# A change to a kernel

A Trainium2 kernel in raw Bass. Each change is traced through the code before it is run; then its result is given, and at the end why.

## The inputs

From the reference program:

~~~python
D_MODEL = 1024
BATCH = 1
SEQ = 512
DEPTH = 1
DEC_BATCH = 8
DEC_SEQ = 8
PAST_LEN = 2048
PAGE_SIZE = 128
HEAD_DIM = 64
MIX_WIDTH = D_MODEL
A_WIDTH = MIX_WIDTH // 2
B_WIDTH = MIX_WIDTH - A_WIDTH
A_HEADS = A_WIDTH // HEAD_DIM
B_HEADS = B_WIDTH // (2 * HEAD_DIM)
B_VDIM = 2 * HEAD_DIM
DILATIONS = ((128, 1), (512, 4), (2048, 16))
WINDOW_MAX = 2048
BAND_BLOCK = 128
D_FF = ((8 * D_MODEL // 3 + 127) // 128) * 128
ROPE_THETA = 10000.0
LN_EPS = 1e-5
RMS_EPS = 1e-5
DEEPNORM_ALPHA = (2.0 * DEPTH) ** 0.25
DEEPNORM_BETA = (8.0 * DEPTH) ** -0.25
FFN_RES = 0.5
N_ADA = 9
QKV_SPLITS = (A_WIDTH, 2 * A_WIDTH, 3 * A_WIDTH,
              3 * A_WIDTH + 2 * B_HEADS * HEAD_DIM,
              3 * A_WIDTH + 4 * B_HEADS * HEAD_DIM)
QKV_WIDTH = 3 * A_WIDTH + 4 * B_HEADS * HEAD_DIM + B_HEADS * B_VDIM
kernel_name = "hybrid_dilated_diff_attn_decoder_step"
_drawn_inputs = setup_inputs
def setup_inputs(seed: int = 0) -> dict:
    key = jax.random.key(seed)
    ks = jax.random.split(key, 24)
    f32 = jnp.float32
    n_pages = PAST_LEN // PAGE_SIZE
    n_pool = (DEC_BATCH * n_pages * 5) // 4
    w_buf = min(WINDOW_MAX, PAST_LEN)
    def nrm(k, shape, scale=1.0):
        return jax.random.normal(k, shape, f32) * scale
    perm = jax.random.permutation(ks[8], n_pool)
    page_table = perm[: DEC_BATCH * n_pages].reshape(DEC_BATCH, n_pages).astype(jnp.int32)
    return {
        "x_prompt": nrm(ks[0], (BATCH, SEQ, D_MODEL)),
        "x_sample": nrm(ks[1], (DEC_BATCH, DEC_SEQ, D_MODEL)),
        "c_prompt": nrm(ks[2], (BATCH, D_MODEL)),
        "c_sample": nrm(ks[3], (DEC_BATCH, D_MODEL)),
        "cache_win_k": nrm(ks[4], (DEPTH, DEC_BATCH, w_buf, A_HEADS, HEAD_DIM)),
        "cache_win_v": nrm(ks[5], (DEPTH, DEC_BATCH, w_buf, A_HEADS, HEAD_DIM)),
        "cache_diff_k": nrm(ks[6], (DEPTH, n_pool, PAGE_SIZE, B_HEADS, 2, HEAD_DIM)),
        "cache_diff_v": nrm(ks[7], (DEPTH, n_pool, PAGE_SIZE, B_HEADS, B_VDIM)),
        "page_table": page_table,
        "ln_g": 1.0 + nrm(ks[9], (DEPTH, 3, D_MODEL), 0.02),
        "ln_b": nrm(ks[10], (DEPTH, 3, D_MODEL), 0.02),
        "w_ada": nrm(ks[11], (DEPTH, D_MODEL, N_ADA * D_MODEL), D_MODEL ** -0.5),
        "b_ada": nrm(ks[12], (DEPTH, N_ADA * D_MODEL), 0.02),
        "ffn1_w_in": nrm(ks[13], (DEPTH, D_MODEL, 2 * D_FF), D_MODEL ** -0.5),
        "ffn1_w_out": nrm(ks[14], (DEPTH, D_FF, D_MODEL), DEEPNORM_BETA * D_FF ** -0.5),
        "ffn2_w_in": nrm(ks[15], (DEPTH, D_MODEL, 2 * D_FF), D_MODEL ** -0.5),
        "ffn2_w_out": nrm(ks[16], (DEPTH, D_FF, D_MODEL), DEEPNORM_BETA * D_FF ** -0.5),
        "w_qkv": nrm(ks[17], (DEPTH, D_MODEL, QKV_WIDTH), D_MODEL ** -0.5),
        "w_o": nrm(ks[18], (DEPTH, MIX_WIDTH, D_MODEL), DEEPNORM_BETA * MIX_WIDTH ** -0.5),
        "diff_lambda": nrm(ks[19], (DEPTH, 4, HEAD_DIM), 0.1),
        "subln_g": 1.0 + nrm(ks[20], (DEPTH, B_VDIM), 0.02),
    }
def setup_inputs(seed=0):
    import zlib
    import numpy as np
    out = dict(_drawn_inputs(seed))
    spreads = {}
    factors = {'diff_lambda': 3.619, 'subln_g': 29.619, 'cache_win_k': 3.828, 'cache_win_v': 3.541}
    for name, (base, spread) in spreads.items():
        noise = np.random.default_rng([zlib.crc32(name.encode()), seed]).standard_normal(out[name].shape)
        drawn = base * np.exp(spread * noise) if base else spread * noise
        out[name] = __import__('jax').numpy.asarray(drawn.astype(out[name].dtype))
    for name, factor in factors.items():
        out[name] = (out[name] * factor).astype(out[name].dtype)
    return out
~~~

## The kernel

This version passes the check below. Parts that the changes do not touch are left out, as marked.

~~~python
import math
from contextlib import ExitStack
import concourse.bass as bass
import numpy as np
from concourse import mybir
F32 = mybir.dt.float32
F32R = mybir.dt.float32r
I32 = mybir.dt.int32
ALU = mybir.AluOpType
ACT = mybir.ActivationFunctionType
AX_X = mybir.AxisListType.X
ds = bass.ds
P = 128
D = 1024
DB = D // P
NPR = 512
PT_ = NPR // P
NB = 8
NS = 8
# ... lines 20 to 25 stand in the diff
NC_ = 1 + NB
NM = 9
MODS_AHEAD = 2
MODS_WITHIN = NM - MODS_AHEAD
QW = 512
E = 64
# ... lines 32 to 40 left out
WCH = HB * P
# ... lines 42 to 80 left out
def build(nc, x_prompt, x_sample, c_prompt, c_sample, win_k, win_v, diff_k, diff_v, page_table, ln_g, ln_b,
# ... lines 82 to 84 left out
    with ExitStack() as ctx:
        sems = {}
        def sem(name):
            if name not in sems:
                sems[name] = ctx.enter_context(nc.semaphore(name))
            return sems[name]
        at = [nc.sbuf_base + (-nc.sbuf_base) % 64]
        def place(name, shape, dt=F32, offset=None):
            size = int(np.prod(shape[1:])) * 4
            where = at[0] if offset is None else offset
            if offset is None:
                at[0] += (size + 63) // 64 * 64
            assert where + size <= nc.sbuf_usable_end, name
            return nc.alloc_sbuf_tensor_at(name, shape, dt, offset=where), where + (size + 63) // 64 * 64
        ident, _ = place("ident", [P, P])
        one_d, _ = place("one_d", [P, P])
        one_v, _ = place("one_v", [P, P])
        modT, _ = place("modT", [P, NM, DB, NC_])
        colT, _ = place("colT", [P, 128])
# ... lines 104 to 109 stand in the diff
        w32, o = place("w32", [P, 2, WCH])
        wreg.append(o)
        whi, o = place("whi", [P, 2, WCH], F32R)
        wreg.append(o)
        wlo, treg = place("wlo", [P, 2, WCH], F32R)
        tmp, _ = place("tmp", [P, 4, T])
# ... lines 116 to 121 stand in the diff
        AHALF = DB // 2 * D * 4
        hslots, lslots = freg + FB * T * 4 - 2 * AHALF, fend - 2 * AHALF
        xtok, o = place("xtok", [P, PT_, D], offset=freg)
        cT, o = place("cT", [P, DB, 32], offset=o)
        assert o <= hslots
        wada = [place(f"wada{n}", [P, DB // 2, D], offset=(hslots, lslots)[n // 2] + n % 2 * AHALF)[0] for n in range(4)]
        xstok, o = place("xstok", [NSM, D], offset=freg + FB * T * 4)
        modrow, o = place("modrow", [P, 256], offset=max(o, freg + (FB + MODS_WITHIN) * T * 4))
        assert o <= lslots and freg + MODS_WITHIN * T * 4 <= freg + PT_ * D * 4
        ctok, o = place("ctok", [NC_, D], offset=hreg)
# ... lines 132 to 160 left out
        assert o <= hreg
        S = (S0, S1)
        PTp0, o = place("PTp0", [P, PT_, NPR], offset=wreg[0])
        VH0, o = place("VH0", [P, PT_, P], offset=o)
        assert o <= wreg[1]
        PP, o = place("PP", [P, 4, NPR], offset=wreg[1])
        QP, o = place("QP", [P, 2, 2, P], offset=o)
        assert o <= wreg[2]
# ... lines 169 to 174 stand in the diff
        ps = ctx.enter_context(nc.psum_tensor("ps", [P, 8, 512], F32))
        block = ctx.enter_context(nc.Block())
        def pairs(eng, n, body, tail=0, head=1):
            for s in range(2 * head):
                body(s, s % 2)
            with eng.Fori(head, n // 2 - tail) as i:
                body(2 * i, 0)
                body(2 * i + 1, 1)
            for s in range(n - 2 * tail, n):
                body(s, s % 2)
        class Weights:
            def __init__(self, name, chunks, width, before, run=0):
                self.chunks, self.width, self.before, self.base = chunks, width, before, run * chunks
                self.landed = [sem(f"{name}_landed{slot}") for slot in range(2)]
                self.hi, self.lo, self.used = sem(name + "_hi"), sem(name + "_lo"), sem(name + "_used")
# ... lines 190 to 195 left out
        def load_chunk(ph, c, slot, src, nk):
            if not (isinstance(c, int) and c < 2):
                nc.sync.wait_ge(ph.lo, ph.base + c - 1)
            elif ph.before:
                nc.sync.wait_ge(ph.before.lo, ph.before.base + ph.before.chunks - 1 + c)
            dst = w32[:, slot, 0:ph.width].rearrange("p (k n) -> p k n", k=nk)
            nc.sync.dma_start(dst, src).then_inc(ph.landed[slot], 16)
        def split_hi(ph, c, slot):
            n = c // 2 * 16 if isinstance(c, int) else (c - slot) * 8
            nc.scalar.wait_ge(ph.landed[slot], 8 * ph.base + n + 16)
            if not (isinstance(c, int) and c < 2):
                nc.scalar.wait_ge(ph.used, ph.base + c - 1)
            elif ph.before:
                nc.scalar.wait_ge(ph.before.used, ph.before.base + ph.before.chunks - 1 + c)
            w = ph.width
            nc.scalar.activation(whi[:, slot, 0:w], w32[:, slot, 0:w], ACT.Copy).then_inc(ph.hi, 1)
        def split_lo(ph, c, slot):
            nc.vector.wait_ge(ph.hi, ph.base + c + 1)
# ... lines 214 to 224 stand in the diff
                wl = wlo[:, slot, k * P:(k + 1) * P]
                for n, (w, x) in enumerate(((wh, xhi), (wh, xlo), (wl, xhi))):
                    for h in range(2):
                        m = pe.matmul(ps[:, banks + h, 0:TH], w, x[:, kk, h * TH:(h + 1) * TH],
                                      start=(kk == 0 and n == 0), stop=(kk == kall - 1 and n == 2))
            m.then_inc(ph.used, 1)
        def fuse_affine(st):
            eng = nc.gpsimd
            a, b = modT[:, 3 * st + 1, :, :], modT[:, 3 * st, :, :]
            wide = lambda c: colT[:, c + (st - 1) * DB:c + st * DB].unsqueeze(2).to_broadcast([P, DB, NC_])
            eng.tensor_tensor(fuse[:], a, wide(96), ALU.mult).then_inc(sem("fused"), 1)
            eng.wait_ge(sem("fused"), 3 * st - 2)
# ... lines 237 to 254 stand in the diff
                eng.scalar_tensor_tensor(out=tmp[:, d % 2, 0:NPR], in0=xT[:, d, 0:NPR], scalar=modT[:, 3 * st + 1, d, 0:1],
                                         in1=hhi[:, d, 0:NPR].bitcast(F32), op0=ALU.mult,
                                         op1=ALU.subtract).then_inc(sem("step_rest"), 1)
                if d == 3:
                    eng.wait_ge(sem("step_shi"), st + 1)
                    eng.tensor_tensor(hlo[:, :, NPR:T], tmp[:, 2, 0:DB * NSM].rearrange("p (d s) -> p d s", s=NSM),
                                      hhi[:, :, NPR:T].bitcast(F32), ALU.subtract).then_inc(sem("step_slo"), 1)
        def modulate_scalar(st):
            eng = nc.scalar
            def lower(d):
                eng.wait_ge(sem("step_rest"), st * DB + d + 1)
                eng.activation(hlo[:, d, 0:NPR], tmp[:, d % 2, 0:NPR], ACT.Identity, bias=modT[:, 3 * st, d, 0:1],
                               scale=1.0).then_inc(sem("step_hlo"), 1)
# ... lines 268 to 271 left out
            for d in range(DB):
                if st > 0:
                    eng.wait_ge(sem("step_nrm"), (st - 1) * DB + d + 1)
                else:
                    eng.wait_ge(sem("x_copied"), d + 1)
                eng.activation(hhi[:, d, 0:NPR], xT[:, d, 0:NPR], ACT.Identity, bias=modT[:, 3 * st, d, 0:1],
                               scale=modT[:, 3 * st + 1, d, 0:1]).then_inc(sem("step_hhi"), 1)
# ... lines 279 to 285 left out
        def modulate_pool(st):
# ... lines 287 to 290 left out
            else:
                eng.wait_ge(sem("step_snrm"), st)
            hs = tmp[:, 2, 0:DB * NSM].rearrange("p (d b s) -> p d b s", b=NB, s=NS)
            xs = xT[:, :, NPR:T].rearrange("p d (b s) -> p d b s", s=NS)
            wide = lambda i: modT[:, i, :, 1:NC_].unsqueeze(3).to_broadcast([P, DB, NB, NS])
            eng.tensor_tensor(hs, xs, wide(3 * st + 1), ALU.mult).then_inc(sem("step_sh"), 1)
            eng.wait_ge(sem("step_sh"), 2 * st + 1)
            eng.tensor_tensor(hs, hs, wide(3 * st), ALU.add).then_inc(sem("step_sh"), 1)
            eng.wait_ge(sem("step_sh"), 2 * st + 2)
            eng.wait_ge(sem("step_rest"), st * DB + DB)
            for d in range(DB):
# ... lines 302 to 340 stand in the diff
                                         op0=ALU.mult, op1=ALU.add)
                eng.scalar_tensor_tensor(out=xT[:, d, TH:NPR], in0=ps[:, b + 1, 0:NPR - TH], scalar=gate,
                                         in1=xT[:, d, TH:NPR], op0=ALU.mult, op1=ALU.add)
                if d >= 1:
                    eng.wait_ge(sem("step_res"), st * DB + d)
                gs = tmp[:, 2, 0:NSM].rearrange("p (b s) -> p b s", s=NS)
                eng.tensor_tensor(gs, ps[:, b + 1, NPR - TH:TH].rearrange("p (b s) -> p b s", s=NS),
                                  modT[:, i_gate, d, 1:NC_].unsqueeze(2).to_broadcast([P, NB, NS]),
                                  ALU.mult).then_inc(sem("step_gs"), 1)
                eng.wait_ge(sem("step_gs"), st * DB + d + 1)
                eng.tensor_tensor(xT[:, d, NPR:T], xT[:, d, NPR:T], tmp[:, 2, 0:NSM],
                                  ALU.add).then_inc(sem("step_res"), 1)
                if n_half == 2 and 2 * d + 3 < n:
# ... lines 354 to 413 stand in the diff
        def ffn_in_scalar(st, ffn, ph):
            eng = nc.scalar
            def body(j, par):
                last = isinstance(j, int) and j == FB - 1
                if not last:
                    split_hi(ph, 2 * j + 2, 0)
                eng.wait_ge(ph.used, ph.base + 2 * j + 1)
                if not (isinstance(j, int) and j < 2):
                    eng.wait_ge(sem("ffn_mul"), ffn * FB + j - 1)
                eng.activation(tmp[:, par, :].rearrange("p (h t) -> p h t", h=2), ps[:, 0:2, 0:TH],
                               ACT.Silu).then_inc(sem("ffn_silu"), 1)
                if not last:
                    split_hi(ph, 2 * j + 3, 1)
                if ffn == 0 and isinstance(j, int) and j < MODS_WITHIN:
                    ada_row(MODS_AHEAD + j)
                eng.wait_ge(sem("ffn_mul"), ffn * FB + j + 1)
                eng.activation(ffhi[:, ds(j, 1), :].rearrange("p a t -> p (a t)"), tmp[:, 2 + par, :],
                               ACT.Copy).then_inc(sem("ffn_ffhi"), 1)
            pairs(eng, FB, body, tail=1, head=ADA_PAIRS if ffn == 0 else 1)
        def ffn_in_vector(st, ffn, ph):
            eng = nc.vector
            def body(j, par):
                last = isinstance(j, int) and j == FB - 1
                if not last:
                    split_lo(ph, 2 * j + 2, 0)
                eng.wait_ge(ph.used, ph.base + 2 * j + 2)
                eng.wait_ge(sem("ffn_silu"), ffn * FB + j + 1)
                if not (isinstance(j, int) and j < 2):
                    eng.wait_ge(sem("ffn_fflo"), ffn * FB + j - 1)
                half = lambda ap: ap.rearrange("p (h t) -> p h t", h=2)
                eng.tensor_tensor(half(tmp[:, 2 + par, :]), half(tmp[:, par, :]), ps[:, 2:4, 0:TH],
                                  ALU.mult).then_inc(sem("ffn_mul"), 1)
                if ffn == 0 and isinstance(j, int) and 1 <= j <= MODS_WITHIN:
                    ada_vector(MODS_AHEAD + j - 1)
                if not last:
                    split_lo(ph, 2 * j + 3, 1)
                eng.wait_ge(sem("ffn_ffhi"), ffn * FB + j + 1)
                eng.tensor_tensor(fflo[:, ds(j, 1), :].rearrange("p a t -> p (a t)"), tmp[:, 2 + par, :],
                                  ffhi[:, ds(j, 1), :].rearrange("p a t -> p (a t)").bitcast(F32),
                                  ALU.subtract).then_inc(sem("ffn_fflo"), 1)
            pairs(eng, FB, body, tail=1, head=ADA_PAIRS if ffn == 0 else 1)
        def ffn_loads(ffn, ph_in, ph_out, w_in, w_out):
# ... lines 456 to 458 left out
            def body(j, par):
                for gu in range(2):
                    load_chunk(ph_in, 2 * j + gu, gu, wi[:, :, ds(j * P + gu * FF, P)], DB)
                    if ffn == 0 and isinstance(j, int) and 1 <= j < NM - MODS_AHEAD - 1:
                        ada_load(2 * (j + MODS_AHEAD + 1) + gu)
                if ffn == 0 and isinstance(j, int) and j == 0:
                    for n in range(4):
                        ada_load(2 * MODS_AHEAD + n)
# ... lines 467 to 478 left out
        def ada_products(i, kh):
            pe = nc.tensor
            if kh == 0 and i >= 2:
                pe.wait_ge(sem("mod_row"), i - 1)
            n = 2 * i + kh
            pe.wait_ge(sem(f"ada_landed{n % 4}"), 16 * (n // 4 + 1))
            for k in range(4 * kh, 4 * kh + 4):
                for j in range(4):
                    m = pe.matmul(ps[32 * j:32 * j + 32, 4 + i % 2, 0:256], cT[:, k, :],
                                  wada[n % 4][:, k % 4, j * 256:(j + 1) * 256], start=(k == 0), stop=(k == DB - 1),
                                  tile_position=(0, 32 * j))
            m.then_inc(sem("ada_used"), 1)
# ... lines 491 to 504 left out
        def ada_vector(i):
# ... lines 506 to 510 left out
            eng.tensor_tensor(dst, src, b, ALU.add).then_inc(sem("mod_bias"), 1)
            eng.wait_ge(sem("mod_bias"), i + 1)
            a, m = {0: (0.0, 1.0), 1: (1.0, 1.0), 2: (0.0, (0.5, 1.0, 0.5)[i // 3])}[i % 3]
            eng.tensor_scalar(modT[:, i, :, :], modT[:, i, :, :], a, m, ALU.add, ALU.mult).then_inc(sem("mods"), 1)
        def start_sync():
# ... lines 516 to 523 left out
            eng.dma_start(lamb[:].rearrange("p a b -> p (a b)"),
                          diff_lambda.rearrange("l a e -> l (a e)").to_broadcast([P, 4 * E])).then_inc(sem("lam_landed"), 16)
            eng.dma_start(pages[:], page_table.rearrange("b n -> (b n)").unsqueeze(0)).then_inc(sem("pages"), 16)
            eng.dma_start(xtok[:], x_prompt.rearrange("b (t p) d -> p (b t) d", p=P)).then_inc(sem("x_landed"), 16)
            eng.dma_start(xstok[:], x_sample.rearrange("b s d -> (b s) d")).then_inc(sem("x_landed"), 16)
            for n in range(2 * MODS_AHEAD):
                ada_load(n)
        def start_pool():
            eng = nc.gpsimd
            eng.memset(cT[:], 0.0).then_inc(sem("pool_set"), 1)
# ... lines 534 to 539 stand in the diff
            pe.wait_ge(sem("csil"), 1)
            for k in range(DB):
                m = pe.transpose(ps[:, 0, k * 16:k * 16 + NC_], csil[:, k * P:(k + 1) * P], ident[0:NC_, 0:NC_])
            m.then_inc(sem("c_turned"), 1)
            pe.wait_ge(sem("rows_landed"), 64)
            pe.transpose(ps[:, 7, 0:121], rows[0:121, :], ident[0:121, 0:121]).then_inc(sem("rows_turned"), 1)
            pe.wait_ge(sem("x_landed"), 32)
            for k in range(DB):
                m = pe.transpose(ps[:, 3, k * NSM:(k + 1) * NSM], xstok[:, k * P:(k + 1) * P], ident[0:NSM, 0:NSM])
# ... lines 549 to 563 left out
        def start_scalar():
# ... lines 565 to 567 left out
            eng.wait_ge(sem("pool_set"), 1)
# ... lines 569 to 572 left out
            eng.activation(stat[:, 0:2], stat[:, 0:2], ACT.Exp).then_inc(sem("lam_exp"), 1)
            for k in range(DB):
                eng.wait_ge(sem("x_turned"), k + 1)
                eng.activation(xT[:, k, 0:NPR], ps[:, k % 3, :], ACT.Copy).then_inc(sem("x_copied"), 1)
            for i in range(MODS_AHEAD):
                ada_row(i)
        def start_vector():
# ... lines 580 to 582 left out
            eng.tensor_tensor(lamp[:], l4[:, :, 0, :], l4[:, :, 1, :], ALU.mult).then_inc(sem("lam_mul"), 1)
            eng.wait_ge(sem("lam_mul"), 1)
            eng.reduce_sum(stat[:, 0:2], lamp[:], AX_X).then_inc(sem("lam_dots"), 1)
# ... lines 586 to 589 left out
            eng.tensor_copy(xT[:, :, NPR:T], ps[:, 3, :].rearrange("p (k s) -> p k s", s=NSM)).then_inc(sem("xs_copied"), 1)
            eng.wait_ge(sem("lam_exp"), 1)
            eng.tensor_tensor(stat[:, 2:3], stat[:, 1:2], stat[:, 0:1], ALU.subtract).then_inc(sem("lam_sub"), 1)
            eng.wait_ge(sem("lam_sub"), 1)
            eng.tensor_scalar(stat[:, 3:4], stat[:, 2:3], -LAM_INIT, None, ALU.add).then_inc(sem("lam"), 1)
# ... lines 595 to 597 left out
            eng.wait_ge(sem("mods"), MODS_AHEAD)
            eng.wait_ge(sem("xs_copied"), 1)
        ROTS = (0, 1, 3, 4)
        VS = (2, 5)
# ... lines 602 to 605 left out
        def qkv_sync():
# ... lines 607 to 614 left out
            def store(g):
                op, os_ = (flat(a) for a in outs[g])
                ready = "rot" if g in ROTS else "vout"
                base = (ROTS if g in ROTS else VS).index(g) * (PT_ + 1)
                for t in range(PT_ + 1):
                    eng.wait_ge(sem(ready), (base + t + 1) * (2 if g in ROTS else 1))
# ... lines 621 to 624 left out
            for g in range(6):
                for c in range(4):
                    load_chunk(qkv, 4 * g + c, c % 2, w[:, 2 * c:2 * c + 2, g * QW:(g + 1) * QW], 2)
                if g == 0:
                    eng.wait_ge(out1.used, 2 * DB)
# ... lines 630 to 645 left out
            m.then_inc(sem("qk_turned"), 1)
        def tile_summed(eng, g, t):
            if t < PT_:
                eng.wait_ge(sem("qkv_sum"), PT_ * g + t + 1)
            else:
# ... lines 651 to 657 stand in the diff
                        slot = c % 2
                        pe.wait_ge(qkv.lo, 4 * g + c + 1)
                        if g == 0:
# ... lines 661 to 666 stand in the diff
                                    pe.wait_ge(sem("qkv_read"), ROTS.index(g0) * (PT_ + 1) + t0 + 1)
                                else:
                                    pe.wait_ge(sem("vout"), VS.index(g0) * (PT_ + 1) + t0 + 1)
                            for k in range(2):
                                kk = 2 * c + k
                                wh = whi[:, slot, k * QW:(k + 1) * QW]
                                wl = wlo[:, slot, k * QW:(k + 1) * QW]
                                for x, w, n3 in ((hhi, wh, 0), (hlo, wh, 1), (hhi, wl, 2)):
                                    m = pe.matmul(ps[0:n, qkv_bank(g, t), :], x[:, kk, t * P:t * P + n], w,
# ... lines 676 to 678 left out
                        m.then_inc(qkv.used, 1)
# ... lines 680 to 682 left out
        def qkv_scalar():
            eng = nc.scalar
            def copy_turned(g, t):
# ... lines 686 to 690 left out
                eng.activation(dst, src, ACT.Copy, scale=(SCALE if g in (0, 3) else 1.0)).then_inc(sem("qk_copied"), 1)
# ... lines 692 to 707 left out
        def qkv_vector():
            eng = nc.vector
            def rotate(g, t):
# ... lines 711 to 718 left out
                eng.tensor_tensor(half(0), src, tab(0), ALU.mult).then_inc(sem("rope_cos"), 1)
                eng.tensor_tensor(half(1), src, tab(1), ALU.mult).then_inc(sem("qkv_read"), 1)
# ... lines 721 to 798 left out
        def attend_sync():
# ... lines 800 to 803 left out
            def load(b, i, is_v):
# ... lines 805 to 815 left out
                slot = kv(2 * is_v + c % 2)
# ... lines 817 to 828 left out
            def body(b, run):
                for i in quarters(b):
                    if alive(b):
                        load(b, i, 0)
                    if isinstance(b, int) and b == 0 and i == 1:
                        eng.wait_ge(sem("qk_turned"), 4 * (PT_ + 1))
                        eng.wait_ge(sem("kept1"), 16 * (PT_ + 1))
                        eng.wait_ge(sem("kept4"), 16 * (PT_ + 1))
                        eng.dma_start(new_ab[:].rearrange("p a b c -> p (a b c)"), new_ab_d).then_inc(sem("new_masks"), 16)
                    vb, vi = back(b, i, LAG)
                    if alive(vb):
                        load(vb, vi, 1)
# ... lines 841 to 843 left out
        def attend_pool():
# ... lines 845 to 852 left out
            def body(b, run):
                pm = mixer_of(b, run)
                for i in quarters(b):
                    if not alive(b):
                        continue
                    m, c = divmod(i, 4)
                    n = QUARTERS * b + i
                    if c == 0:
                        if positive(n - 4):
                            eng.wait_ge(sem("d_sc"), n - 4)
                        for h in range(2):
                            r = slice(h * E, (h + 1) * E)
                            eng.tensor_copy(QB[r, m, :, h * NS:(h + 1) * NS],
                                            QT[r, 4 * m:4 * m + 4, ds(b * NS + NPR, NS)]).then_inc(sem("d_qb"), 1)
                        eng.wait_ge(sem("d_qb"), 4 * b + 2 * m + 2)
                    h, q = step_of(pm, i)
                    r = slice(h * E, (h + 1) * E)
                    if positive(n - 1):
                        eng.wait_ge(sem("p_score"), n - 1)
                    eng.tensor_copy(QP[r, h, q % 2, :], QT[r, ds(b, 1), q * P:(q + 1) * P].rearrange("p a t -> p (a t)")).then_inc(sem("p_query"), 1)
                    eng.wait_ge(sem("p_query"), n + 1)
                    if pm == 1 and i == 6 or pm == 0 and i in (2, 6):
                        hd = head_of(pm, b, i)
                        if positive(hd - (pm == 0)):
                            eng.wait_ge(sem("p_pv"), hd - (pm == 0))
                        if pm == 1:
                            src = V[:, 1, 0:PT_, ds(b * P - 4 * P, P)]
                        else:
                            src = V[:, 0, 0:PT_, ds(b * P + i // 4 * E, E)]
                        eng.tensor_copy(head_values(pm, i)[:, :, 0:(P if pm else E)], src).then_inc(sem("p_values"), 1)
                        eng.wait_ge(sem("p_values"), hd + 1)
            over_sequences(eng, body)
        def attend_tensor():
# ... lines 886 to 899 left out
            def scores(b, i):
# ... lines 901 to 906 left out
                for f in range(4):
                    mm = pe.matmul(ps[32 * f:32 * f + 32, 2, 0:w], QB[:, m, f, :], KC[:, f, 0:w], start=True, stop=True,
                                   tile_position=(0, 32 * f))
                mm.then_inc(sem("d_sc"), 1)
            def scores_new(b, i):
# ... lines 912 to 914 left out
                for f in range(4):
                    mm = pe.matmul(ps[32 * f:32 * f + 32, 5, 0:NSM], QB[:, m, f, :], KT[:, 4 * m + f, NPR:T], start=True, stop=True,
                                   tile_position=(0, 32 * f))
# ... lines 918 to 933 left out
            def values(b, i):
# ... lines 935 to 940 left out
                for k in range(CH[m][c]):
                    tile = tile0(m, c) + k
                    kw = keys_of(m, tile)
                    for f in range(4):
                        mm = pe.matmul(ps[32 * f:32 * f + 32, 4, 0:P], PTd[0:kw, tile, 32 * f:32 * f + 32],
                                       kv(2 + c % 2)[0:kw, k, f * P:(f + 1) * P], start=(tile == 0), stop=(tile == sum(CH[m]) - 1),
                                       tile_position=(0, 32 * f), skip_group_check=True)
                    if tile == 0:
                        for f in range(4):
                            pe.matmul(ps[32 * f:32 * f + 32, 4, 0:P], PTd[0:NSM, NPAGE, 32 * f:32 * f + 32],
                                      V[0:NSM, m, PT_, f * P:(f + 1) * P], start=False, stop=False,
                                      tile_position=(0, 32 * f), skip_group_check=True)
# ... lines 953 to 973 left out
            def prompt_values(b, i, pm):
# ... lines 975 to 981 left out
                for kt in range(PT_):
                    wv = P if pm else E
                    out = ps[:, 7, kt * P:NPR] if pm else ps[i // 4 * E:(i // 4 + 1) * E, 7, kt * P:NPR]
                    mm = pe.matmul(out, head_values(pm, i)[:, kt, 0:wv], turned(pm, i)[:, kt, kt * P:NPR], start=(kt == 0), stop=(kt == PT_ - 1),
                                   skip_group_check=True)
                mm.then_inc(sem("p_pv"), 1)
            def body(b, run):
# ... lines 989 to 1023 left out
        def attend_scalar():
# ... lines 1025 to 1064 left out
            def body(b, run):
                for i in quarters(b):
                    lb, li = back(b, i, LAG)
                    tb, ti = back(b, i, 1)
                    if alive(b):
                        evacuate(b, i, 0)
                        prompt_exp(b, i, mixer_of(b, run))
                    if alive(lb):
                        copy_weights(lb, li, False)
                    if alive(lb) and li % 4 == 0:
                        copy_weights(lb, li, True)
                    if alive(b):
                        evacuate(b, i, 2)
                    if alive(tb) and is_turn(mixer_of(tb, run), ti):
                        prompt_copy(tb, ti, mixer_of(tb, run))
                    if i % 4 == 0 and alive(tb):
                        exp(tb, ti // 4)
                    if norm_head(b, i, run, 3):
                        eng.wait_ge(sem("p_out"), b + 4)
                        eng.activation(rms, QT[:, ds(b - 1, 1), 0:NPR].rearrange("p a t -> p (a t)"), ACT.Square).then_inc(sem("r_sq"), 1)
                    if norm_head(b, i, run, 4):
                        eng.wait_ge(sem("r_mean"), b - 4)
                        eng.activation(rms, ps[:, 7, :], ACT.Sqrt, bias=stat[:, 5:6], scale=1.0).then_inc(sem("r_std"), 1)
# ... lines 1088 to 1090 left out
        def attend_vector():
# ... lines 1092 to 1110 left out
            def prompt_norm(b, i, pm):
# ... lines 1112 to 1116 left out
                own, first = PP[:, i % 4, 0:w], PP[:, (i - 1) % 4, 0:w]
# ... lines 1118 to 1129 left out
            def top(b, i):
                m, c = divmod(i, 4)
                w, o = chunk_keys(m, c), key0(m, tile0(m, c))
                bias = past_a[:, o:o + w] if m == 0 else zeros[:, 0:w]
# ... lines 1134 to 1136 left out
            def body(b, run):
# ... lines 1138 to 1281 left out
        def _(sp):
# ... lines 1283 to 1293 left out
        def _(pool):
# ... lines 1295 to 1297 left out
            pool.wait_ge(sem("step_xa"), DB)
# ... lines 1299 to 1306 left out
        def _(act):
# ... lines 1308 to 1323 left out
        def _(dve):
# ... lines 1325 to 1341 left out
        def _(pe):
# ... lines 1343 to 1377 left out
~~~

## The check

Each version is built for the chip and then run in the instruction-level simulator with its race detector on. The run must end, and the outputs must be finite and agree with the reference within bounds. A version can fail by a data race, a semaphore race, a deadlock, NaN or inf, wrong values, a read of memory that it has not written, or a refusal by the build. The simulator fills memory that was never written with NaN and refuses most reads of bytes that still belong to an earlier tile.

## Change 1, to the kernel above

~~~diff
--- before.py
+++ after.py
@@ -20,6 +20,7 @@
 NSM = NB * NS
 T = NPR + NSM
 TH = T // 2
+TQ = T // 4
 FF = 2816
 FB = FF // P
 HB = FB // 2
@@ -104,6 +105,8 @@
         stat, _ = place("stat", [P, 64])
         colA, _ = place("colA", [P, 48])
         fuse, _ = place("fuse", [P, DB, NC_])
+        one_h, _ = place("one_h", [P, P])
+        sel, _ = place("sel", [P, 4, P])
         pages, _ = place("pages", [1, NB * NPAGE], I32)
         xT, _ = place("xT", [P, DB, T])
         wreg = [at[0]]
@@ -116,6 +119,7 @@
         hreg = at[0]
         hhi, _ = place("hhi", [P, DB, T], F32R)
         hlo, hend = place("hlo", [P, DB, T], F32R)
+        sqh, _ = place("sqh", [P, DB, T], offset=hreg)
         freg = at[0]
         ffhi, _ = place("ffhi", [P, FB, T], F32R)
         fflo, fend = place("fflo", [P, FB, T], F32R)
@@ -169,6 +173,7 @@
         PTp1, o = place("PTp1", [P, PT_, NPR], offset=wreg[2])
         VH1, o = place("VH1", [P, PT_, P], offset=o)
         assert o <= treg
+        sqf, o = place("sqf", [P, DB, T], offset=freg)
         ytok, o = place("ytok", [P, PT_ + 1, D], offset=freg)
         def kv(slot):
             return kv01[:, slot] if slot < 2 else kv23[:, slot - 2]
@@ -214,11 +219,21 @@
             w = ph.width
             nc.vector.tensor_tensor(wlo[:, slot, 0:w], w32[:, slot, 0:w], whi[:, slot, 0:w].bitcast(F32),
                                     ALU.subtract).then_inc(ph.lo, 1)
-        def chunk_products(ph, slot, nk, xhi, xlo, k0, kall, banks, halves=None):
+        def block_products(ph, slot, k, xhi, xlo, kk, kall, banks, h):
+            m = None
+            wh = whi[:, slot, k * P:(k + 1) * P]
+            wl = wlo[:, slot, k * P:(k + 1) * P]
+            for n, (w, x) in enumerate(((wh, xhi), (wh, xlo), (wl, xhi))):
+                m = nc.tensor.matmul(ps[:, banks + h, 0:TH], w, x[:, kk, h * TH:(h + 1) * TH],
+                                     start=(kk == 0 and n == 0), stop=(kk == kall - 1 and n == 2))
+            return m
+        def chunk_products(ph, slot, nk, xhi, xlo, k0, kall, banks, halves=None, middle=None):
             pe = nc.tensor
             m = None
             for k in range(nk):
                 kk = k0 + k
+                if middle and k == middle[0]:
+                    middle[1]()
                 if halves:
                     pe.wait_ge(sem(halves[0]), halves[1] + kk + 1)
                 wh = whi[:, slot, k * P:(k + 1) * P]
@@ -237,18 +252,38 @@
             eng.tensor_tensor(b, b, fuse[:], ALU.add).then_inc(sem("fused"), 1)
             eng.tensor_tensor(a, a, wide(72), ALU.mult).then_inc(sem("fused"), 1)
             eng.wait_ge(sem("fused"), 3 * st)
+        def centre(st, d):
+            eng = nc.vector
+            if d == 0:
+                eng.wait_ge(sem("step_mean"), st + 1)
+                eng.wait_ge(sem("step_sq"), (st + 1) * DB)
+            eng.tensor_tensor(xT[:, d, 0:NPR], xT[:, d, 0:NPR], ps[:, 6, 0:NPR], ALU.subtract).then_inc(sem("step_cen"), 1)
+        def centre_samples(st):
+            nc.vector.tensor_tensor(xT[:, :, NPR:T], xT[:, :, NPR:T],
+                                    ps[:, 4, TQ:TQ + NSM].unsqueeze(1).to_broadcast([P, DB, NSM]),
+                                    ALU.subtract).then_inc(sem("step_scen"), 1)
+        def normalise(st, d):
+            eng = nc.vector
+            if d == 0:
+                eng.wait_ge(sem("step_bc"), st + 1)
+            eng.wait_ge(sem("step_cen"), st * DB + d + 1)
+            eng.tensor_tensor(xT[:, d, 0:NPR], xT[:, d, 0:NPR], ps[:, 7, 0:NPR], ALU.mult).then_inc(sem("step_nrm"), 1)
+        def normalise_samples(st):
+            eng = nc.vector
+            eng.wait_ge(sem("step_scen"), st + 1)
+            eng.tensor_tensor(xT[:, :, NPR:T], xT[:, :, NPR:T],
+                              ps[:, 5, TQ:TQ + NSM].unsqueeze(1).to_broadcast([P, DB, NSM]),
+                              ALU.mult).then_inc(sem("step_snrm"), 1)
         def modulate_vector(st):
             eng = nc.vector
-            def normalise(d):
-                if st > 0:
-                    eng.tensor_tensor(xT[:, d, 0:NPR], xT[:, d, 0:NPR], tmp[:, 3, 0:NPR], ALU.mult).then_inc(sem("step_nrm"), 1)
             if st > 0:
-                eng.tensor_tensor(xT[:, :, NPR:T], xT[:, :, NPR:T], tmp[:, 3, NPR:T].unsqueeze(1).to_broadcast([P, DB, NSM]),
-                                  ALU.mult).then_inc(sem("step_snrm"), 1)
-            normalise(0)
+                normalise(st - 1, 0)
+                normalise_samples(st - 1)
             for d in range(DB):
-                if d + 1 < DB:
-                    normalise(d + 1)
+                if st > 0 and d + 1 < DB:
+                    if d + 1 >= CENTRED:
+                        centre(st - 1, d + 1)
+                    normalise(st - 1, d + 1)
                 eng.wait_ge(sem("step_hhi"), st * DB + d + 1)
                 if d >= 2:
                     eng.wait_ge(sem("step_hlo"), st * DB + d - 1)
@@ -302,39 +337,92 @@
                 g = colA[:, (st - 1) * DB + d:(st - 1) * DB + d + 1] if st else ALPHA
                 b = colA[:, 24 + (st - 1) * DB + d:25 + (st - 1) * DB + d] if st else 0.0
                 eng.tensor_scalar(xT[:, d, :], xT[:, d, :], g, b, ALU.mult, ALU.add).then_inc(sem("step_xa"), 1)
+        def squares(st):
+            return sqf if st == 1 else sqh
         def project_tensor(st, ph, nk_chunk, n_half, xhi, xlo, halves=None):
             pe = nc.tensor
             kall = nk_chunk * n_half
-            def body(d, par):
-                if not (isinstance(d, int) and d < 2):
+            def quarter(j):
+                return slice(32 * j, 32 * j + 32), slice(j * TQ, (j + 1) * TQ)
+            def shift():
+                pe.wait_ge(sem("step_acc"), st * (DB - 1) + 3)
+                pe.matmul(ps[:, 6, 0:NPR], one_h[:], tmp[:, 3, 0:NPR], start=True, stop=True)
+                pe.matmul(ps[:, 4, 0:NSM], one_h[:], tmp[:, 3, NPR:T], start=True, stop=True).then_inc(sem("step_s"), 1)
+            def variance(d):
+                pe.wait_ge(sem("step_sq"), st * DB + d + 1)
+                for j in range(4):
+                    r, c = quarter(j)
+                    m = pe.matmul(ps[r, 5, 0:TQ], one_d[:, 0:32], squares(st)[:, d, c], start=(d == 0), stop=(d == DB - 1),
+                                  tile_position=(0, 32 * j))
+                m.then_inc(sem("step_var"), 1)
+            def mean_quarters(x, first):
+                for j in range(4):
+                    r, c = quarter(j)
+                    m = pe.matmul(ps[r, 4, 0:TQ], one_d[:, 0:32], x[:, c], start=first, stop=not first,
+                                  tile_position=(0, 32 * j), skip_group_check=True)
+                return m
+            def mean_wide(x, first):
+                pe.matmul(ps[:, 6, 0:NPR], one_d[:], x[:, 0:NPR], start=first, stop=not first)
+                return pe.matmul(ps[:, 4, TQ:TQ + NSM], one_d[:], x[:, NPR:T], start=False, stop=not first, skip_group_check=True)
+            for d in range(DB):
+                if d >= 2:
                     pe.wait_ge(sem("step_res"), st * DB + d - 1)
                 for hh in range(n_half):
-                    slot = hh if n_half == 2 else par
+                    slot = hh if n_half == 2 else d % 2
                     pe.wait_ge(ph.lo, ph.base + n_half * d + hh + 1)
-                    first = isinstance(d, int) and d == 0
-                    chunk_products(ph, slot, nk_chunk, xhi, xlo, hh * nk_chunk, kall, 2 * par, halves if first else None)
-            pairs(pe, DB, body)
+                    chunk_products(ph, slot, nk_chunk, xhi, xlo, hh * nk_chunk, kall, 2 * (d % 2), halves if d == 0 else None,
+                                   (5, shift) if n_half == 1 and d == 4 else None)
+                    if n_half == 2 and hh == 0 and d == 4:
+                        shift()
+                    if n_half == 2 and hh == 0 and d == 7:
+                        for v in range(6):
+                            variance(v)
+                if n_half == 1 and d == 6:
+                    for v in range(4):
+                        variance(v)
+            for v in range(6 if n_half == 2 else 4, DB - 1):
+                variance(v)
             pe.wait_ge(sem("step_acc"), (st + 1) * (DB - 1))
-            for h in range(2):
-                m = pe.matmul(ps[:, 4 + h, 0:TH], one_d[:], tmp[:, 3, h * TH:(h + 1) * TH], start=True, stop=True)
-            m.then_inc(sem("step_mean"), 1)
-            for d in range(DB):
-                pe.wait_ge(sem("step_sq"), st * DB + d + 1)
-                for h in range(2):
-                    m = pe.matmul(ps[:, 6 + h, 0:TH], one_d[:], tmp[:, d % 3, h * TH:(h + 1) * TH],
-                                  start=(d == 0), stop=(d == DB - 1))
-                m.then_inc(sem("step_var"), 1)
+            mean_quarters(tmp[:, 3, :], True)
+            mean_wide(tmp[:, 3, :], True)
+            pe.wait_ge(sem("step_res"), (st + 1) * DB)
+            mean_quarters(xT[:, DB - 1, :], False).then_inc(sem("step_mq"), 1)
+            mean_wide(xT[:, DB - 1, :], False).then_inc(sem("step_mean"), 1)
+            variance(DB - 1)
+            pe.wait_ge(sem("step_rs"), st + 1)
+            for j in range(3):
+                pe.matmul(ps[:, 7, j * TQ:(j + 1) * TQ], sel[:, j, :], tmp[:, 1, 0:TQ], start=True, stop=True)
+            pe.matmul(ps[:, 7, 3 * TQ:NPR], sel[:, 3, :], tmp[:, 1, 0:NPR - 3 * TQ], start=True, stop=True)
+            pe.matmul(ps[:, 5, TQ:TQ + NSM], sel[:, 3, :], tmp[:, 1, NPR - 3 * TQ:TQ], start=True,
+                      stop=True).then_inc(sem("step_bc"), 1)
+        CENTRED = 3
         def project_vector(st, ph, n_half, i_gate, after):
             eng = nc.vector
             n = DB * n_half
+            def shift(d):
+                eng.wait_ge(sem("step_xa"), st * DB + d + 1)
+                eng.tensor_tensor(xT[:, d, 0:NPR], xT[:, d, 0:NPR], ps[:, 6, 0:NPR], ALU.subtract).then_inc(sem("step_sub"), 1)
+            def shift_samples(d0):
+                eng.tensor_tensor(xT[:, d0:d0 + 4, NPR:T], xT[:, d0:d0 + 4, NPR:T],
+                                  ps[:, 4, 0:NSM].unsqueeze(1).to_broadcast([P, 4, NSM]),
+                                  ALU.subtract).then_inc(sem("step_sub"), 1)
             if n_half == 2:
                 split_lo(ph, 0, 0)
                 split_lo(ph, 1, 1)
             for d in range(DB):
                 if n_half == 2 and 2 * d + 2 < n:
                     split_lo(ph, 2 * d + 2, 0)
+                if d == DB - 1 and after:
+                    split_lo(after, 0, 0)
+                if d == 4:
+                    eng.wait_ge(sem("step_s"), st + 1)
+                    for later in range(4, DB):
+                        shift(later)
+                    shift_samples(4)
                 eng.wait_ge(ph.used, ph.base + n_half * (d + 1))
                 eng.wait_ge(sem("step_xa"), st * DB + d + 1)
+                if d >= 4:
+                    eng.wait_ge(sem("step_sub"), 10 * st + 5)
                 b = 2 * (d % 2)
                 gate = modT[:, i_gate, d, 0:1]
                 eng.scalar_tensor_tensor(out=xT[:, d, 0:TH], in0=ps[:, b, 0:TH], scalar=gate, in1=xT[:, d, 0:TH],
@@ -354,60 +442,103 @@
                     split_lo(ph, 2 * d + 3, 1)
                 if n_half == 1 and d + 2 < n:
                     split_lo(ph, d + 2, d % 2)
-                if d >= 1:
+                accs = st * (DB - 1)
+                if d == 4:
+                    eng.wait_ge(sem("step_acc"), accs + 3)
+                    eng.scalar_tensor_tensor(out=tmp[:, 3, 0:NPR], in0=ps[:, 6, 0:NPR], scalar=-4.0, in1=tmp[:, 3, 0:NPR],
+                                             op0=ALU.mult, op1=ALU.add)
+                    eng.scalar_tensor_tensor(out=tmp[:, 3, NPR:T], in0=ps[:, 4, 0:NSM], scalar=-4.0, in1=tmp[:, 3, NPR:T],
+                                             op0=ALU.mult, op1=ALU.add).then_inc(sem("step_acc"), 1)
+                    for earlier in range(4):
+                        shift(earlier)
+                    shift_samples(0)
+                if 1 <= d < DB - 1:
                     if d >= 2:
-                        eng.wait_ge(sem("step_acc"), st * (DB - 1) + d - 1)
+                        eng.wait_ge(sem("step_acc"), accs + d - (d < 4))
                     eng.wait_ge(sem("step_res"), st * DB + d + 1)
                     eng.tensor_tensor(tmp[:, 3, :], xT[:, 0, :] if d == 1 else tmp[:, 3, :], xT[:, d, :],
                                       ALU.add).then_inc(sem("step_acc"), 1)
             if after:
-                split_lo(after, 0, 0)
-            eng.wait_ge(sem("step_mean"), st + 1)
-            halves = lambda ap: ap.rearrange("p (h t) -> p h t", h=2)
-            for d in range(DB):
-                eng.tensor_tensor(halves(xT[:, d, :]), halves(xT[:, d, :]), ps[:, 4:6, 0:TH],
-                                  ALU.subtract).then_inc(sem("step_cen"), 1)
-            if after:
                 split_lo(after, 1, 1)
+            eng.wait_ge(sem("step_msq"), st + 1)
+            eng.wait_ge(sem("step_var"), (st + 1) * DB)
+            eng.tensor_tensor(tmp[:, 0, TQ:2 * TQ], ps[:, 5, 0:TQ], tmp[:, 0, 0:TQ], ALU.subtract).then_inc(sem("step_vv"), 1)
+            centre(st, 0)
             eng.wait_ge(sem("step_std"), st + 1)
-            eng.reciprocal(tmp[:, 3, :], tmp[:, 3, :]).then_inc(sem("step_rs"), 1)
-            eng.wait_ge(sem("step_rs"), st + 1)
+            eng.reciprocal(tmp[:, 1, 0:TQ], tmp[:, 0, 2 * TQ:3 * TQ]).then_inc(sem("step_rs"), 1)
+            centre_samples(st)
+            for d in range(1, DB if st == 2 else CENTRED):
+                centre(st, d)
             if st == 2:
-                for d in range(DB):
-                    eng.tensor_tensor(xT[:, d, :], xT[:, d, :], tmp[:, 3, :], ALU.mult).then_inc(sem("step_nrm"), 1)
+                normalise(st, 0)
+                normalise_samples(st)
+                for d in range(1, DB):
+                    normalise(st, d)
         def project_scalar(st, ph, n_half, i_ln, after):
             eng = nc.scalar
-            for c in range(0 if n_half == 2 else 2, DB * n_half):
+            n = DB * n_half
+            def square(d):
+                eng.wait_ge(sem("step_sub"), 10 * st + 10)
+                eng.wait_ge(sem("step_res"), st * DB + d + 1)
+                eng.activation(squares(st)[:, d, :], xT[:, d, :], ACT.Square).then_inc(sem("step_sq"), 1)
+            eng.activation(stat[:, 60:61], stat[:, 5:6], ACT.Sqrt)
+            for c in range(0 if n_half == 2 else 2, n):
                 split_hi(ph, c, c % 2)
+                if n_half == 2 and c >= 11:
+                    for d in {11: (0, 1), 12: (2, 3), 13: (4,), 14: (), 15: (5,)}[c]:
+                        square(d)
+                if n_half == 1 and c == 7:
+                    for d in range(5):
+                        square(d)
             if after:
                 split_hi(after, 0, 0)
+            for d in (6,) if n_half == 2 else (5, 6):
+                square(d)
+            if after:
                 split_hi(after, 1, 1)
-            for d in range(DB):
-                eng.wait_ge(sem("step_cen"), st * DB + d + 1)
-                if d >= 3:
-                    eng.wait_ge(sem("step_var"), st * DB + d - 2)
-                eng.activation(tmp[:, d % 3, :], xT[:, d, :], ACT.Square).then_inc(sem("step_sq"), 1)
-            eng.wait_ge(sem("step_var"), st * DB + DB)
-            eng.activation(tmp[:, 3, :].rearrange("p (h t) -> p h t", h=2), ps[:, 6:8, 0:TH], ACT.Sqrt,
-                           bias=stat[:, 5:6], scale=1.0).then_inc(sem("step_std"), 1)
+            square(DB - 1)
+            eng.wait_ge(sem("step_mq"), st + 1)
+            eng.activation(tmp[:, 0, 0:TQ], ps[:, 4, 0:TQ], ACT.Square).then_inc(sem("step_msq"), 1)
+            eng.wait_ge(sem("step_vv"), st + 1)
+            eng.activation(tmp[:, 0, 2 * TQ:3 * TQ], tmp[:, 0, TQ:2 * TQ], ACT.Sqrt, bias=stat[:, 5:6],
+                           scale=1.0).then_inc(sem("step_std"), 1)
             for d in range(DB if st == 2 else 0):
+                eng.wait_ge(sem("step_snrm"), st + 1)
                 eng.wait_ge(sem("step_nrm"), st * DB + d + 1)
                 g = colT[:, 72 + i_ln * DB + d:73 + i_ln * DB + d]
                 b = colT[:, 96 + i_ln * DB + d:97 + i_ln * DB + d]
                 eng.activation(xT[:, d, :], xT[:, d, :], ACT.Identity, bias=b, scale=g).then_inc(sem("step_x"), 1)
         def ffn_in_tensor(st, ffn, ph):
             pe = nc.tensor
-            pe.wait_ge(sem("step_slo"), st + 1)
+            def first_pair():
+                if ffn == 0:
+                    ada_products(MODS_AHEAD, 0)
+                    ada_products(MODS_AHEAD, 1)
+                for k in range(DB + 2):
+                    for gu in range(2):
+                        if k == 0:
+                            pe.wait_ge(ph.lo, ph.base + gu + 1)
+                        if k < DB:
+                            pe.wait_ge(sem("step_hlo"), st * DB + k + 1)
+                            block_products(ph, gu, k, hhi, hlo, k, DB, 2 * gu, 0)
+                    for gu in range(2):
+                        if k >= 2:
+                            if k == 2:
+                                pe.wait_ge(sem("step_slo"), st + 1)
+                            m = block_products(ph, gu, k - 2, hhi, hlo, k - 2, DB, 2 * gu, 1)
+                            if k == DB + 1:
+                                m.then_inc(ph.used, 1)
             def body(j, par):
                 mod = MODS_AHEAD + j if ffn == 0 and isinstance(j, int) else NM
+                if isinstance(j, int) and j == 0:
+                    first_pair()
+                    return
                 for gu in range(2):
                     if mod < NM:
                         ada_products(mod, gu)
-                    if not (isinstance(j, int) and j < 1):
-                        pe.wait_ge(sem("ffn_mul" if gu else "ffn_silu"), ffn * FB + j)
+                    pe.wait_ge(sem("ffn_mul" if gu else "ffn_silu"), ffn * FB + j)
                     pe.wait_ge(ph.lo, ph.base + 2 * j + gu + 1)
-                    first = isinstance(j, int) and j == gu == 0
-                    chunk_products(ph, gu, DB, hhi, hlo, 0, DB, 2 * gu, ("step_hlo", st * DB) if first else None)
+                    chunk_products(ph, gu, DB, hhi, hlo, 0, DB, 2 * gu)
                     if gu == 0 and MODS_AHEAD < mod <= NM and isinstance(j, int) and j <= MODS_WITHIN and ffn == 0:
                         ada_turn(mod - 1 if mod < NM else NM - 1)
             pairs(pe, FB, body, head=ADA_PAIRS if ffn == 0 else 1)
@@ -534,6 +665,12 @@
             eng.memset(one_d[:], 1.0 / D).then_inc(sem("pool_set"), 1)
             eng.memset(one_v[:], 1.0 / P).then_inc(sem("pool_set"), 1)
             eng.memset(stat[:, 5:6], LN_EPS).then_inc(sem("pool_set"), 1)
+            eng.memset(one_h[:], 2.0 / D).then_inc(sem("pool_set"), 1)
+            eng.memset(sel[:], 0.0).then_inc(sem("pool_set"), 1)
+            eng.wait_ge(sem("pool_set"), 6)
+            for j in range(4):
+                eng.memset(sel[32 * j:32 * j + 1, j, :], 1.0).then_inc(sem("pool_set"), 1)
+            eng.wait_ge(sem("pool_set"), 10)
         def start_tensor():
             pe = nc.tensor
             pe.wait_ge(sem("ident_landed"), 16)
@@ -651,7 +788,6 @@
                 eng.wait_ge(qkv.used, 4 * g + 4)
         def qkv_tensor():
             pe = nc.tensor
-            pe.wait_ge(sem("step_slo"), 2)
             for g in range(7):
                 for c in range(4):
                     if g < 6:
@@ -661,6 +797,8 @@
                             pe.wait_ge(sem("step_hlo"), DB + 2 * c + 2)
                         for t in range(PT_ + 1):
                             n = tokens(t)
+                            if g == 0 and c == 0 and t == PT_:
+                                pe.wait_ge(sem("step_slo"), 2)
                             if c == 0 and 5 * g + t >= 6:
                                 g0, t0 = divmod(5 * g + t - 6, 5)
                                 if g0 in ROTS:
~~~

### Trace

1. Hunks in order.
   - `TQ = 144`.
   - New `one_h`, `sel`. `sqh` lies over `hhi`, `sqf` over `freg`.
   - `block_products`, and `chunk_products` with `middle`.
   - `centre` and `normalise` read banks 6, 7, 4, 5.
   - `project_tensor`: `shift` (banks 6, 4), `variance` (bank 5), means (banks 4, 6), broadcasts (banks 7, 5). Semaphores: `step_s`, `step_var`, `step_mq`, `step_mean`, `step_bc`.
   - `project_vector`: `step_sub`, altered `step_acc`, `step_vv`, `step_rs`, `step_cen`.
   - `project_scalar`: squares, `step_msq`, `step_std`, a spare write to `stat[:, 60:61]`.
   - `first_pair` for the FFN; the `step_slo` wait moved in `qkv_tensor`; `start_pool` memsets.

2. Space. Printed placements: three 512, 2624 (`modT`), 512, 256, 192, 320, 512 (`one_h`), 2048 (`sel`), 512, 18432 (`xT`), 33792 (three weight buffers), 9216 (`tmp`), 36864, 101376. The sum is 208192 bytes, up from 205632. The Trainium skill's SBUF page gives about 208 KiB usable, 212992, which leaves 4800 before the base offset. Lines 132 to 160 are left out; nothing printed exceeds the limit.

3. Setup values. `pool_set` counts cT, one_d, one_v, stat, one_h, sel = 6. `wait_ge(sem("pool_set"), 6)` precedes the four row memsets, which start at partitions 0, 32, 64, 96. The tensor queue reaches `one_h` only through `step_acc`, which follows `step_xa` from the pool, which follows `pool_set` 10. The constants are written before use.

4. `step_acc` for st=0. d=1,2,3 give 3. At d=4 the correction gives 4, then the add 5; d=5 gives 6; d=6 gives 7 = DB-1. The waits `accs + d - (d < 4)` are 1, 2, 4, 5, 6. They match, and for st=1 everything moves by 7.

5. Shift arithmetic. After d=3 `tmp[:, 3]` holds four blocks, 512 features, and `one_h` is 2/1024, so bank 6 holds their mean s. The scalar -4.0 corrects the sum. Blocks 4..7 are shifted before their residual and 0..3 after theirs, each once. `step_sub` takes 4+1, then 4+1. `10 * st + 5` guards later blocks, and `10 * st + 10` guards squares. Values are consistent.

6. Does the shift deadlock with weights, n_half=2? Tensor finishes chunk 8 (used 9), then waits `step_acc` 3, made at d=3. Vector at d=4 first does `split_lo(10)`, needing `split_hi(10)` and used 9, already given. Then `step_s` arrives. With n_half=1 the wait sits at k=5 of chunk 4, whose `lo` was made at d=2. No cycle.

7. Squares, n_half=2. c=11: `split_hi` needs used 10; squares 0, 1 need `step_sub` 10. Vector's `split_lo(11)` needs hi 12, issued before those squares, so the shift of 0..3 proceeds. c=15 needs used 14; square 5 needs res 6, made before d=6. Tensor at d=7 waits sq 6 only after incrementing used 15, so `split_hi(after, 0)` and the new early `split_lo(after, 0)` can run. For n_half=1, `after` slot 0 needs used 7, and chunk 6 has its `lo` since d=4. Square 6 needs res 7, and `split_hi(after, 1)` needs used 8, which chunk 7 supplies. These orders finish.

8. Is `sqh` over live data? In stages 0 and 2 the projection reads `ffhi`/`fflo`, and the squares wait for residuals that follow the whole FFN input. The next write of `hhi` waits `step_nrm`, hence `step_bc`, hence `step_var` of all eight. For stage 1, `sqf` lies where attention buffers lay. The call naming its operands is left out; no printed line keeps a reader alive there after four residuals.

9. Written bits. `mean_quarters(..., True)` starts in all four quadrants of bank 4 and clears their bits; the PSUM page says that a start clears bank by quadrant. `mean_wide` then writes columns 144:208 with start=False onto clear bits, so it overwrites. The second pass adds in both places. Bank 5 accumulates d=0..7 per quadrant, as `ada_products` does. Later starts in bank 7 clear bits, not data, so the quarters survive.

10. Broadcast. Rows 32j of `tmp[:, 1, 0:144]` hold quarter j. Columns 0, 144, 288 take full quarters; 432:512 takes 80, and the samples take 80:144, 64 values. All 128 rows are finite, since M=32 fills each quadrant. The reader waits `step_rs`. Vector overwrites `tmp[:, 1]` only after `step_bc`.

11. Bank 4 at the end: is it shared? `mean_quarters(xT...).then_inc(sem("step_mq"), 1)` is followed by the bank 6 matmul of 512 columns and the bank 4 matmul at 144:208. Scalar waits only `step_mq` and reads `ps[:, 4, 0:TQ]`. No semaphore orders that read against the last write. Bytes are disjoint, but the bank and quadrants are the same; the PSUM page warns that simultaneous access collides.

12. How close are they? On fp32 the 512-column matmul stands between. Its exact fp32 time is not stated by the Trainium skill, but even 512 columns at 2.4 GHz take 213 ns, and a multi-pass fp32 product takes longer. The read of 144 columns takes 186 + 120 ns by the ScalarE formula. So the read can end before the bank 4 write if fp32 takes several passes; the margin is not guaranteed. Bytes do not race. This stays an open hazard at bank level.

13. Other bank readers. `shift_samples` in bank 4 and `shift` in bank 6 end before the add of `step_acc` 7 in the strict FIFO of vector, and tensor waits for that. `vv` reads bank 5 after `step_var`. Bank 5 is rewritten after `step_rs`. Centring reads bank 6 after `step_mean`. Closed.

14. Deferred centring. Stage 0 issues centre 0,1,2, then 3..7 in `modulate_vector(1)`; each `normalise` waits `(st) * DB + d + 1`. At st-1=0, d=3 waits 4, just made by `centre`. `step_nrm` totals 8 per stage. `CENTRED` is bound before the bodies are called. Stage 2 centres all eight, then normalises, and scalar waits `step_snrm` 3.

15. `first_pair`. k=0..7 fills columns 0:288 in banks 0 and 2; k=2..9 fills 288:576 in banks 1 and 3 after `step_slo`. `ph.used` rises for gu=0 after banks 0 and 1 are complete, then for gu=1. Silu reads banks 0:2 after used 1, while tensor writes bank 3. `ada_products(2, ·)` still runs for ffn 0. The starts are one per bank. Correct.

16. QKV. The sample tile t=4 waits `step_slo` 2 at g=0, c=0; tiles 0..3 read only columns 0:512, guarded by `step_hlo`. `qkv_bank` is left out. Banks 4 and 5 are free once hlo exists, since `normalise_samples` precedes it on vector; banks 6 and 7 would not be, but nothing printed assigns them to these tiles.

17. Weighing. Counts, values, aliasing and progress close. The riskiest new access is scalar's `ps[:, 4, 0:TQ]` read beside the last `mean_wide`. Its own bytes are closed by `step_mq`, and the bank write is separated only by the bank 6 matmul. If the detector demands order by bank, this would be met first, as a PSUM conflict. If it judges bytes or actual overlap, the version should pass. The forecast leans narrowly to a pass.

Verdict before the run: it passes the check (chance of passing: 58 in 100).

### Result

The version failed with a data race.

~~~text
PsumBankConflict: PSUM bank conflict (core 0): Activation READ(ps) and the earlier PE WRITE(ps) both use PSUM bank 4, partitions 0-31, and nothing orders them: the earlier instruction is PE instruction #3565 and engine Activation is only synchronized with PE instructions through #3563.
Prior Instruction I-11413 :  PE Matmult out=[dt.float32@ps_set+2192:[[4096, 128], [1, 64]]] in=[dt.float32@xT_60_set+4544:[[4608, 128], [1, 64]], dt.float32@one_d_50_set:[[128, 128], [1, 128]]] start_tensor_calc=False stop_tensor_calc=True tile_size=(128, 128) tile_position=(0, 0)  update:S[step_mean]++1
Current Instruction I-5067 : ACT Activation wait:S[step_mq]>=1 out=[dt.float32@tmp_64_set:[[2304, 128], [1, 144]]] in=[dt.float32@ps_set+2048:[[4096, 128], [1, 144]], 0, 1, 0] func=ActivationFunctionType.Square  update:S[step_msq]++1
~~~

## Trying a fix

Step 11 of the trace found this fault. The Activation read is the `ACT.Square` at offset 2048, released by `step_mq`, which covers PE only through #3563. PE #3565 is the last `mean_wide` product, at offset 2192, carrying `step_mean`. The bank 4 product must come before `step_mq`.

~~~diff
--- before.py
+++ after.py
@@ -362,6 +362,7 @@
                                   tile_position=(0, 32 * j), skip_group_check=True)
                 return m
-            def mean_wide(x, first):
-                pe.matmul(ps[:, 6, 0:NPR], one_d[:], x[:, 0:NPR], start=first, stop=not first)
+            def mean_prompt(x, first):
+                return pe.matmul(ps[:, 6, 0:NPR], one_d[:], x[:, 0:NPR], start=first, stop=not first)
+            def mean_samples(x, first):
                 return pe.matmul(ps[:, 4, TQ:TQ + NSM], one_d[:], x[:, NPR:T], start=False, stop=not first, skip_group_check=True)
             for d in range(DB):
@@ -385,8 +386,10 @@
             pe.wait_ge(sem("step_acc"), (st + 1) * (DB - 1))
             mean_quarters(tmp[:, 3, :], True)
-            mean_wide(tmp[:, 3, :], True)
+            mean_samples(tmp[:, 3, :], True)
+            mean_prompt(tmp[:, 3, :], True)
             pe.wait_ge(sem("step_res"), (st + 1) * DB)
-            mean_quarters(xT[:, DB - 1, :], False).then_inc(sem("step_mq"), 1)
-            mean_wide(xT[:, DB - 1, :], False).then_inc(sem("step_mean"), 1)
+            mean_quarters(xT[:, DB - 1, :], False)
+            mean_samples(xT[:, DB - 1, :], False).then_inc(sem("step_mq"), 1)
+            mean_prompt(xT[:, DB - 1, :], False).then_inc(sem("step_mean"), 1)
             variance(DB - 1)
             pe.wait_ge(sem("step_rs"), st + 1)
~~~

`step_mq` now rises with the last write to bank 4, and only the bank 6 product follows it, which `centre` awaits through `step_mean`. Each semaphore still gains one per stage, the sample product still follows the start in `mean_quarters`, and no space is added. `centre_samples` reads bank 4 after both. What remains is a second fault that this one hid, in the written bits or in the left-out attention lines of stage 1. Chance of passing: 77 in 100.

The patched version passed the check.

The run confirms that the simulator accepts the new order; the patched version was not run on a chip. The patch cures the fault and gives up only a `step_mq` signal ahead of one 64-column product. Two phrases are too wide: "only the bank 6 product follows it" omits `variance(DB - 1)` and the `sel` products, in banks 5 and 7, and "Each semaphore still gains one per stage" holds for `step_mq` and `step_mean`, not for `step_acc`.

## Why change 1 failed

The deciding rule is in the Trainium skill's PSUM page: two engines must be ordered per bank and 32-partition quadrant, disjoint columns included. Before the change the `step_mean` signal followed both mean products, VectorE read banks 4 and 5 only after it, and ScalarE did not read them there.

A chip is exposed too: that page measures a collision error and mostly wrong data for a ScalarE read that overlaps a TensorE write.

The trace in hindsight. Step 11 found the exact pair and said that no semaphore orders it. Step 12 then weighed durations: "So the read can end before the bank 4 write if fp32 takes several passes". Its "Bytes do not race" is true but settles nothing, since the PSUM rule goes by bank and quadrant, and the step itself left the hazard at bank level open.

The timing was also incomplete. `square(DB - 1)` stands ahead of the read on ScalarE and covers 576 columns, about 186 + 0.833 × 576 = 666 ns by the ScalarE formula that step 12 used. It waits for the same `step_res` count that releases the last mean matmuls, so the read may well begin late, near the bank 4 write.

Step 17 made the result depend on whether the detector judges by bank, and chose a pass. The missing order in the printed code was enough for a data race. The patched version passed, so the check found no second fault behind this one. The space sum in step 2 recounts to 208192.

To carry over. When a signal is moved earlier within a run of matmuls, list every later matmul that writes the bank the waiter reads. One of them in the same bank and quadrant is a conflict even at disjoint columns, unless it waits, directly or through other semaphores, for the read to finish, or the read waits for it in the same way; estimated durations do not order it.
